# A change to a kernel

A Trainium2 kernel in Tile. Each change is traced through the code before it is run; then its result is given, and at the end why.

## The inputs

From the reference program:

~~~python
D_MODEL = 1024
BATCH = 1
SEQ = 1024
DEPTH = 2
GRID_W = 64
CTX_LEN = 256
MLA_HEADS = 8
QK_NOPE = 64
QK_ROPE = 32
V_HEAD = 64
Q_LORA = 384
KV_LORA = 256
AXIS_ROPE = QK_ROPE // 2
ROPE_BASE = 10000.0
Q_BLOCK = 128
FNET_GROUPS = 4
FNET_GROUP_W = 64
FNET_W = FNET_GROUPS * FNET_GROUP_W
HYENA_W = 256
HYENA_CONV = 3
FILTER_EMB = 33
FILTER_ORDER = 64
DECAY_TARGET = 1e-2
FAST_DECAY_PCT = 0.3
SLOW_DECAY_PCT = 1.5
MLA_W = MLA_HEADS * V_HEAD
MIX_W = MLA_W + FNET_W + HYENA_W
OFF_Q = 0
OFF_KV = OFF_Q + Q_LORA
OFF_KR = OFF_KV + KV_LORA
OFF_F = OFF_KR + QK_ROPE
OFF_H = OFF_F + FNET_W
IN_W = OFF_H + 3 * HYENA_W
D_FF = 4 * D_MODEL
N_MOD = 6
EPS = 1e-6
kernel_name = "hymba_mla_fnet_hyena_dit_trunk"
_drawn_inputs = setup_inputs
def setup_inputs(seed: int = 0) -> dict:
    key = jax.random.key(seed)
    ks = jax.random.split(key, 26)
    def nrm(k, shape, scale):
        return jax.random.normal(k, shape, jnp.float32) * scale
    D = D_MODEL
    return {
        "x": nrm(ks[0], (BATCH, SEQ, D), 1.0),
        "c": nrm(ks[1], (BATCH, D), 1.0),
        "ctx": nrm(ks[2], (BATCH, CTX_LEN, D), 1.0),
        "c_ctx": nrm(ks[3], (D,), 1.0),
        "norm1_g": 1.0 + nrm(ks[4], (DEPTH, D), 0.05),
        "norm2_g": 1.0 + nrm(ks[5], (DEPTH, D), 0.05),
        "w_mod": nrm(ks[6], (DEPTH, D, N_MOD * D), 0.5 * D ** -0.5),
        "b_mod": nrm(ks[7], (DEPTH, N_MOD * D), 0.01),
        "w_in": nrm(ks[8], (DEPTH, D, IN_W), D ** -0.5),
        "q_norm_g": 1.0 + nrm(ks[9], (DEPTH, Q_LORA), 0.05),
        "kv_norm_g": 1.0 + nrm(ks[10], (DEPTH, KV_LORA), 0.05),
        "w_uq": nrm(ks[11], (DEPTH, Q_LORA, MLA_HEADS * (QK_NOPE + QK_ROPE)), Q_LORA ** -0.5),
        "w_ukv": nrm(ks[12], (DEPTH, KV_LORA, MLA_HEADS * (QK_NOPE + V_HEAD)), KV_LORA ** -0.5),
        "hy_conv_w": nrm(ks[13], (DEPTH, HYENA_CONV, 3 * HYENA_W), HYENA_CONV ** -0.5),
        "hy_conv_b": nrm(ks[14], (DEPTH, 3 * HYENA_W), 0.01),
        "hy_w1": nrm(ks[15], (DEPTH, FILTER_EMB, FILTER_ORDER), FILTER_EMB ** -0.5),
        "hy_b1": nrm(ks[16], (DEPTH, FILTER_ORDER), 0.1),
        "hy_freq": 1.0 + nrm(ks[17], (DEPTH, FILTER_ORDER), 0.05),
        "hy_w2": nrm(ks[18], (DEPTH, FILTER_ORDER, FILTER_ORDER), FILTER_ORDER ** -0.5),
        "hy_b2": nrm(ks[19], (DEPTH, FILTER_ORDER), 0.1),
        "hy_w3": nrm(ks[20], (DEPTH, FILTER_ORDER, 2 * HYENA_W), FILTER_ORDER ** -0.5),
        "hy_d": nrm(ks[21], (DEPTH, HYENA_W), 0.5),
        "w_out": nrm(ks[22], (DEPTH, MIX_W, D), MIX_W ** -0.5),
        "w_mlp1": nrm(ks[23], (DEPTH, D, D_FF), D ** -0.5),
        "w_mlp2": nrm(ks[24], (DEPTH, D_FF, D), D_FF ** -0.5),
        "final_norm_g": 1.0 + nrm(ks[25], (D,), 0.05),
    }
def setup_inputs(seed=0):
    import zlib
    import numpy as np
    out = dict(_drawn_inputs(seed))
    spreads = {}
    factors = {'ctx': 8.0,
     'c_ctx': 3.272,
     'norm1_g': 4.162,
     'q_norm_g': 8.0,
     'kv_norm_g': 8.0,
     'hy_conv_b': 8.0,
     'hy_w1': 4.009,
     'hy_b1': 8.0,
     'hy_freq': 8.0,
     'hy_w2': 3.535,
     'hy_b2': 8.0,
     'hy_w3': 3.245,
     'norm2_g': 4.78}
    for name, (base, spread) in spreads.items():
        noise = np.random.default_rng([zlib.crc32(name.encode()), seed]).standard_normal(out[name].shape)
        drawn = base * np.exp(spread * noise) if base else spread * noise
        out[name] = __import__('jax').numpy.asarray(drawn.astype(out[name].dtype))
    for name, factor in factors.items():
        out[name] = (out[name] * factor).astype(out[name].dtype)
    return out
~~~

## The kernel

This version passes the check below. Parts that the changes do not touch are left out, as marked.

~~~python
import math
from contextlib import ExitStack
import numpy as np
import concourse.bacc as _bacc
import concourse.bass as bass
import concourse.tile as _tile
from concourse import mybir
from concourse.bass_utils import run_bass_kernel_spmd
F32 = mybir.dt.float32
F32R = mybir.dt.float32r
BF16 = mybir.dt.bfloat16
AF = mybir.ActivationFunctionType
ALU = mybir.AluOpType
AX = mybir.AxisListType
PSUM = bass.MemoryType.PSUM
DEPTH = 2
D = 1024
SEQ = 1024
CTX = 256
TT = SEQ + CTX
ND = D // 128
HEADS = 8
EPS = 1e-6
CHUNKS = [(0, 512), (512, 1024), (1024, 1280)]
WRAW = 1024
KPOS = 258
# ... lines 27 to 32 stand in the diff
SWAP8 = [i ^ 8 for i in range(32)]
C_N1, C_N2, C_NF = 0, 16, 32
C_QG, C_KVG = 40, 46
C_BM = 50
C_CW, C_CB = 146, 182
C_HD = 194
C_FB1, C_FRQ, C_FB2 = 198, 199, 200
NCOLS = 201
def trunk(tc, a):
    nc = tc.nc
    V, S, G, T = nc.vector, nc.scalar, nc.gpsimd, nc.tensor
    with ExitStack() as top:
        P0 = top.enter_context(tc.tile_pool(name="P0", bufs=1))
        cols = P0.tile([128, NCOLS], F32, name="cols")
        ident = P0.tile([128, 128], F32, name="ident")
        ones = P0.tile([128, 128], F32, name="ones")
        epsc = P0.tile([128, 1], F32, name="epsc")
        modc = P0.tile([128, DEPTH, 2, 48], F32, name="modc")
        gsc = P0.tile([128, DEPTH, 2, 2, ND], F32, name="gsc")
        inorm = P0.tile([128, DEPTH, 2, 2], F32, name="inorm")
        acol = P0.tile([128, 20], F32, name="acol")
        nc.sync.dma_start(out=cols, in_=a["cols"])
        V.memset(ones, 1.0)
        V.memset(epsc, EPS)
        d_z = tc.dram_tile([2, 128, TT], F32, name="d_z")
        d_x0 = tc.dram_tile([2, 128, TT], F32, name="d_x0")
        d_cat = [tc.dram_tile([128, TT], F32, name=f"d_cat{k}") for k in range(8)]
        d_qr = [tc.dram_tile([2, 128, TT], F32, name=f"d_qr{i}") for i in range(2)]
        d_qk = [[tc.dram_tile([2, 128, TT], F32, name=f"d_qk{w}{pr}") for pr in range(4)] for w in range(2)]
        d_h2 = tc.dram_tile([128, TT], F32, name="d_h2")
# ... lines 63 to 68 stand in the diff
        banks = ["ps", 8]
        now = {}
        def tick():
            for g in list(background):
                g[2] += g[1]
                while g[2] >= 1.0 and g in background:
                    g[2] -= 1.0
                    if next(g[0][0], g) is g:
                        g[0].pop(0)
                        if not g[0]:
                            background.remove(g)
        def spawn(rate, *gens):
            channel = [list(gens), rate, 0.0]
            if gens:
                background.append(channel)
            return channel
        def join(channel, gen):
            channel[0].append(gen)
            if channel not in background:
                background.append(channel)
        def drain(gen):
            for _ in gen:
                pass
        def finish():
            while background:
                tick()
        ring = {"at": 0, "slots": []}
        def slots(*more):
            ring["slots"] = [(P0, "wr", 3)] * 3 + [m for m in more for _ in range(m[2])]
# ... lines 98 to 107 stand in the diff
        def wsplit(t, n):
            hi = P0.tile([128, 1024], F32R, tag="wh", bufs=2, name="wh")
            lo = P0.tile([128, 1024], F32R, tag="wl", bufs=2, name="wl")
            S.copy(hi[:, :n], t[:, :n])
            G.tensor_tensor(lo[:, :n], t[:, :n], hi[:, :n].bitcast(F32), op=ALU.subtract)
            return hi, lo
        def mm3(ps, lh, ll, rh, rl, first, last):
            T.matmul(ps, lhsT=lh, rhs=rh, start=first, stop=False)
            T.matmul(ps, lhsT=lh, rhs=rl, start=False, stop=False)
            T.matmul(ps, lhsT=ll, rhs=rh, start=False, stop=last)
        def split_ps(hi, lo, ps):
            S.copy(hi, ps)
            V.tensor_tensor(lo, ps, hi.bitcast(F32), op=ALU.subtract)
        def split_sb(hi, lo, src, eng=None):
            S.copy(hi, src)
            (eng or V).tensor_tensor(lo, src, hi.bitcast(F32), op=ALU.subtract)
        def load_crow(crow):
            nc.sync.dma_start(out=crow, in_=a["cvecb"])
            S.activation(crow, crow, AF.Silu)
        def modulation(l, crow, which, streams, load=None):
            for s in which:
                for j in range(ND):
                    n = s * ND + j
                    w = (load or wload)(a["wmod"][l, n], 1024)
                    for st in streams(s):
                        jk = nt("junk", BF16, 1024)
                        V.scalar_tensor_tensor(jk, w, 1.0, crow[:, st, :], op0=ALU.mult, op1=ALU.mult,
                                               accum_out=modc[:, l, st, n : n + 1])
                    yield
                for st in streams(s):
                    m = modc[:, l, st, s * ND : (s + 1) * ND]
                    V.tensor_tensor(m, m, cols[:, C_BM + 48 * l + s * ND : C_BM + 48 * l + (s + 1) * ND], op=ALU.add)
                    if s in (1, 4):
                        i = 0 if s == 1 else 1
                        g0 = (C_N1 if s == 1 else C_N2) + l * ND
                        V.scalar_tensor_tensor(gsc[:, l, st, i, :], m, 1.0, cols[:, g0 : g0 + ND], op0=ALU.add, op1=ALU.mult)
        def first_modulation(psp):
            ps = [psp.tile([128, 512], F32, tag="ps", name="psm") for _ in range(2)]
            for k in range(ND):
# ... lines 147 to 150 left out
            pt = psp.tile([128, 512], F32, tag="ps", name="psm")
# ... lines 152 to 157 left out
            p4 = pt[:, :16].rearrange("p (j t) -> p j t", t=2)
# ... lines 159 to 163 left out
        def xcol(xT, m, c0, c1):
            return xT[m][0][:, c0:c1] if c0 < SEQ else xT[m][1][:, c0 - SEQ : c1 - SEQ]
        def square_into(acc, x, tmp, first, eng=None):
# ... lines 167 to 169 left out
        def sums_by(acc, xs):
            def after(mg):
                for m in (2 * mg, 2 * mg + 1):
                    square_into(acc, xs[m], nt("sq")[:, : acc.shape[1]], m == 0)
            return after
        def rstd_diag(acc, n, dim, dg):
            m = n // 128
            ps = now["ps"].tile([128, 512], F32, tag="ps", name="psn")
            for i in range(m):
                T.matmul(ps[:, 2 * i : 2 * i + 2], lhsT=acc[:, i * 128 : i * 128 + 128], rhs=ones[:, :2], start=True, stop=True)
            c = P0.tile([128, 4], F32, tag="rc", bufs=2, name="rc")
            S.activation(c[:, :m], ps[:, 0 : 2 * m : 2], AF.Sqrt, bias=epsc, scale=1.0 / dim)
            V.reciprocal(c[:, :m], c[:, :m])
            V.tensor_tensor(dg.rearrange("p (m t) -> p m t", t=128), ident.unsqueeze(1).to_broadcast([128, m, 128]),
                            c[:, :m].unsqueeze(2).to_broadcast([128, m, 128]), op=ALU.mult)
        def rstd_rows(dg, n, r=None):
            pr = now["ps"].tile([128, 512], F32, tag="ps", name="psn")
            T.matmul(pr[:, :n], lhsT=ones, rhs=dg, start=True, stop=True)
            r = r if r is not None else nt("rstd")
            S.copy(r[:, :n], pr[:, :n])
            return r
        def norm_apply(l, i, xs, hs, st, r, js, share=False):
            n = xs[0].shape[1]
            for j in js:
# ... lines 194 to 196 left out
                hi, lo = hs[j]
# ... lines 198 to 206 left out
        def norm_gen(l, i, xT, c0, c1, hs, acc, dg):
            n = c1 - c0
            xs = [xcol(xT, j, c0, c1) for j in range(ND)]
            yield
            rstd_diag(acc, n, D, dg)
            for _ in range(2 if i == 1 else 1):
                yield
            r = rstd_rows(dg, n)
            norm_apply(l, i, xs, hs, 0 if c0 < SEQ else 1, r, range(4))
            yield
            norm_apply(l, i, xs, hs, 0 if c0 < SEQ else 1, r, range(4, ND))
            yield
        def norm_late(l, xT, c0, c1, hs):
            acc = nt("acc")[:, : c1 - c0]
            after = sums_by(acc, [xcol(xT, j, c0, c1) for j in range(ND)])
# ... lines 222 to 225 left out
        def final_sums(acc, xs, ps):
            add = sums_by(acc, xs)
            def after(mg):
                if mg < 3:
                    return add(mg)
                sq = [nt("sq")[:, : acc.shape[1]] for _ in range(2)]
                for s, x in zip(sq, xs[6:]):
                    S.activation(s, x, AF.Square)
                for i, s in enumerate((acc, *sq)):
                    T.matmul(ps, lhsT=ones, rhs=s, start=i == 0, stop=i == 2)
            return after
        def final_gen(xT, pool, acc, c0, c1, ps=None):
            n = c1 - c0
            if ps is None:
                for _ in range(1):
                    yield
                dg = nt("dg")[:, :n]
# ... lines 243 to 255 left out
        def new_h(pool, chunks):
            return [(c0, c1, [tuple(pool.tile([128, c1 - c0], F32R, name=f"h{u}{c0}_{j}") for u in "hl") for j in range(ND)], [])
                    for c0, c1 in chunks]
# ... lines 259 to 264 left out
        def sine_layers(pool, psp):
# ... lines 266 to 271 left out
            h2 = pool.tile([128, TT], F32, name="h2")
            def sines(lhs, src, cb, dst, n):
                ps = psp.tile([128, 512], F32, tag="ps", name="psf")
# ... lines 275 to 289 left out
        def filters(l, pool, psp):
            rows = slice(64 * l, 64 * l + 64)
            h2 = pool.tile([128, TT], F32, name="h2")
# ... lines 293 to 295 left out
            def filter_tile(t0, dd, acc, first):
# ... lines 297 to 312 left out
                hi, lo = (pool.tile([128, 512], F32R, tag="heho", bufs=10 if l == 0 else 8, name="heho") for _ in range(2))
# ... lines 314 to 385 left out
                        ce = pool.tile([128, 2, 2, 256], F32, tag="ce", bufs=1, name="ce")
# ... lines 387 to 418 left out
        def hyena_apply(l, stream, pool, psp):
            L, t0 = (SEQ, 0) if stream == 0 else (CTX, SEQ)
            R = 4 if L == SEQ else 1
# ... lines 422 to 550 left out
                ps = psp.tile([128, 512], F32, tag="ps", name="psa")
# ... lines 552 to 557 left out
            zh, zl = (pool.tile([1, FCH], F32R, name=f"z{u}") for u in "hl")
# ... lines 559 to 576 left out
                ps = psp.tile([128, 512], F32, tag="ps", name="psa")
# ... lines 578 to 615 left out
                    ps = psp.tile([128, 512], F32, tag="ps", name="psa")
# ... lines 617 to 646 left out
        def in_proj(l, h, pool, psp, open_fn, open_pq, close_h, open_heads):
# ... lines 648 to 654 left out
            def proj(what, chs):
                ws = [wsplit(wload(src, 8 * ncol), 8 * ncol) for src, ncol, _ in what]
                for c0, c1 in chs:
                    hs, todo = by[c0]
                    for g in todo:
                        drain(g)
                    for (wh, wl), (_, ncol, evac) in zip(ws, what):
                        ps = psp.tile([128, 512], F32, tag="ps", name="psi")
# ... lines 663 to 713 left out
            wk = P0.tile([128, ND, 2, 32], F32R, tag="wh", bufs=2, name="wk")
# ... lines 715 to 718 left out
            for c0, c1 in call:
                hs, todo = by[c0]
                for g in todo:
                    drain(g)
                n = c1 - c0
                ps = psp.tile([128, 512], F32, tag="ps", name="psi")
# ... lines 725 to 787 left out
                ps = psp.tile([128, 2, 256], F32, tag="ps", name="psv")
# ... lines 789 to 797 left out
            psr = psp.tile([128, 512], F32, tag="ps", name="psr")
# ... lines 799 to 809 left out
                    ps = psp.tile([128, 512], F32, tag="ps", name="psi")
# ... lines 811 to 820 left out
            def qk_pair(pr, psp, heads=None):
                wh, wl = wsplit(wload(a["wqk"][l, pr], 640), 640)
                for which, (kk, src, chs) in enumerate(((3, cq, cself), (2, ckv, call))):
                    te = chs[-1][1]
                    hi, lo = (t5("qk", F32R) if heads is None else None for u in range(2))
                    for c0, c1 in chs:
                        ps = bank(psp, "psq")
                        for k in range(kk):
                            ks = slice((which * 3 + k) * 128, (which * 3 + k + 1) * 128)
# ... lines 830 to 848 left out
        def new_head(l, h, pool):
            Tq = SEQ if l == DEPTH - 1 else TT
            qk = [pool.tile([128, 2, TT], F32R, tag=f"qk{w}", bufs=2, name="qk") for w in range(2)]
            for w, te in ((0, Tq), (1, TT)):
                src = d_kr[:, :, :te] if w else d_qr[h // 4][:, 32 * (h % 4) : 32 * (h % 4) + 32, :te]
                nc.sync.dma_start(out=qk[w][64:96, :, :te].bitcast(F32), in_=src.rearrange("u p c -> p u c"))
            return qk
        def load_head(l, h, pool, heads, qk):
            if qk is None:
                qk = new_head(l, h, pool)
                rows = slice(64 * (h % 2), 64 * (h % 2) + 64)
# ... lines 860 to 867 left out
        def attention(l, heads, room, hpool, pools, psp, first):
            last = l == DEPTH - 1
# ... lines 870 to 872 left out
            def scores(h, q2, i):
# ... lines 874 to 881 left out
                P = pool.tile([128, TT], F32, tag="p", bufs=4, name="p")
# ... lines 883 to 894 left out
                ac, nac = acol[:, qt : qt + 1], acol[:, 10 + qt : 11 + qt]
# ... lines 896 to 911 left out
            def ptile(nb):
# ... lines 913 to 919 left out
                for _ in range(2):
                    at = shared["t"] = (shared.get("t", -1) + 1) % 7
                    p = pools[-1] if at >= 3 else pool
                    pair.append(p.tile([128, nb, 256], F32R, tag="pt4", bufs=3 if p is pool else 7 - 3, name="pt"))
# ... lines 924 to 981 left out
            for n in range(0, len(units), 2):
                h, q2, _ = units[n]
# ... lines 984 to 995 left out
        def resid(l, s, m, c0, c1, ps, xT):
            st = 0 if c0 < SEQ else 1
            g = modc[:, l, st, s * ND + m : s * ND + m + 1]
            x = xcol(xT, m, c0, c1)
            V.scalar_tensor_tensor(x, ps[:, : c1 - c0], g, x, op0=ALU.mult, op1=ALU.add)
        def half_k(l, s, wsrc, rhs, chs, xT, psp, w0=None, after=None):
            for mg in range(4):
                wh, wl = w0 if mg == 0 and w0 is not None else wsplit(wload(wsrc[mg], 1024), 1024)
                for c0, c1, cc in chs:
                    for u in range(2):
                        ps = psp.tile([128, 512], F32, tag="ps", name="pso")
                        for k in range(4):
                            ks = slice((u * 4 + k) * 128, (u * 4 + k + 1) * 128)
                            rh, rl = (x[:, c0 - cc : c1 - cc] for x in rhs[k][cc])
                            mm3(ps[:, : c1 - c0], wh[:, ks], wl[:, ks], rh, rl, k == 0, k == 3)
                        resid(l, s, 2 * mg + u, c0, c1, ps, xT)
                    if after is not None:
                        after(mg)
                    tick()
        def new_cat(l, pool):
            cself = [c for c in CHUNKS if c[0] < SEQ or l < DEPTH - 1]
            return [{c0: [pool.tile([128, c1 - c0], F32R, name=f"cat{k}_{c0}{u}") for u in range(2)] for c0, c1 in cself}
                    for k in range(4)]
        def load_cat(l, cat, k0):
            for k in range(4):
                for s0, s1 in ((0, SEQ),) if l == DEPTH - 1 else ((0, SEQ), (SEQ, TT)):
                    w = wload(d_cat[k0 + k][:, s0:s1], s1 - s0)
                    for c0 in cat[k]:
                        if s0 <= c0 < s1:
                            split_sb(*cat[k][c0], w[:, c0 - s0 : min(c0 + 512, s1) - s0])
                yield
        def split_cat(cat, raw):
            for k in range(4):
                for c0, (hi, lo) in cat[k].items():
                    split_sb(hi, lo, raw[k][:, c0 : c0 + hi.shape[1]])
        def load_x(l, xT):
            for m in range(ND):
                if l == 0:
                    for u, (s0, s1) in enumerate(((0, SEQ), (SEQ, TT))):
# ... lines 1035 to 1067 stand in the diff
                     pools[0].tile([128, CTX], F32, name=f"xC{j}") if l < DEPTH else None) for j in range(ND)]
        def pool_(name, side="left", space=None, bufs=1):
            kw = dict(name=name, bufs=bufs, reuse_waits="tile")
            if space is not None:
                kw["space"] = space
            else:
                kw["side"] = side
            return tc.tile_pool(**kw)
        def side_job(l, psp, xctx, xs, rctx, raw):
# ... lines 1077 to 1083 stand in the diff
            for k in range(4):
                t = pool.tile([128, TT], F32, name=f"raw{k}")
                nc.sync.dma_start(out=t[:, :te], in_=d_cat[4 + k][:, :te])
                raw.append(t)
            raw.append(wsplit(wload(a["wout"][l, 1, 0], 1024), 1024))
            yield
        both = lambda s: (0, 1)
        xctx = [ExitStack(), ExitStack()]
        hctx = ExitStack()
        xT = alloc_x(xctx, 0)
        pctx = ExitStack()
        h = []
        for l in range(DEPTH):
            last = l == DEPTH - 1
            cself = [c for c in CHUNKS if c[0] < SEQ] if last else CHUNKS
            qctx = ExitStack()
            cctx = ExitStack()
            sctx = ExitStack()
            banks[:] = ["ps", 8]
            if l == 0:
                now["ps"] = pctx.enter_context(pool_("psA", space=PSUM, bufs=8))
            with pctx:
                psp = now["ps"]
                if l == 0:
                    h = new_h(hctx.enter_context(pool_("PH0")), CHUNKS)
                    PCS = sctx.enter_context(pool_("PCS"))
                    with pool_("PN", "right") as PN, pool_("PF") as PF:
                        sines = sine_layers(PF, psp)
                        next(sines)
                        csil = PN.tile([128, ND, 2], F32, name="csil")
# ... lines 1114 to 1116 left out
                        slots((PN, "wr2", 3), (P0, "wh", 2), (P0, "wl", 2))
                        load_x(0, xT)
                        spawn(0.4, sines)
                        rs = [PN.tile([128, c1 - c0], F32, name=f"r{c0}") for c0, c1 in CHUNKS]
                        def first_rstd(i):
                            c0, c1 = CHUNKS[i]
                            dg = nt("dg")[:, : c1 - c0]
                            rstd_diag(rs[i], c1 - c0, D, dg)
                            rstd_rows(dg, c1 - c0, rs[i])
                        crow = PCS.tile([128, 2, 1024], F32, name="crow")
                        for i, (r, (c0, c1, hs, _)) in enumerate(zip(rs, h)):
                            for j in range(ND):
                                square_into(r, xcol(xT, j, c0, c1), nt("sq")[:, : c1 - c0], j == 0, G)
                                tick()
                            if i == 0:
                                load_crow(crow)
                                spawn(0.4, first_modulation(psp))
                                spawn(0.4, modulation(0, crow, (0,), both))
# ... lines 1135 to 1139 left out
                        slots()
                        for r, (c0, c1, hs, _) in zip(rs, h):
                            norm_apply(0, 0, [xcol(xT, j, c0, c1) for j in range(ND)], hs, 0 if c0 < SEQ else 1, r, range(ND), True)
                    xctx[1].close()
                    xctx[0].close()
                else:
                    xctx[1].close()
                PT = qctx.enter_context(pool_(f"PT{l}", "right"))
                if l == 0:
                    PCW = sctx.enter_context(pool_("PCW"))
                    def mod_load(src, n):
                        t = PCW.tile([128, WRAW], F32, tag="wr2", bufs=2, name="wm")
                        nc.sync.dma_start(out=t, in_=src)
                        return t
                    spawn(1.15, modulation(0, crow, (2, 4, 3, 5), both, mod_load))
                def open_fn():
                    return cctx.enter_context(pool_(f"PFN{l}", "right"))
                def open_pq():
                    cctx.close()
                    sctx.close()
                    return qctx.enter_context(pool_(f"PQ{l}", "right"))
                heads, room, actx, hpool = {}, {}, ExitStack(), []
                def open_heads():
                    hpool.append(actx.enter_context(pool_(f"PQK{l}")))
                    room.update((h, new_head(l, h, hpool[0])) for h in range(2))
                    load_head(l, 0, hpool[0], heads, room[0])
                    return room
                last_pair = in_proj(l, h, PT, psp, open_fn, open_pq, hctx.close, open_heads)
# ... lines 1168 to 1174 stand in the diff
                def first():
                    yield from last_pair(psp)
# ... lines 1177 to 1183 stand in the diff
            psp = now["ps"] = pctx.enter_context(pool_(f"psC{l}", space=PSUM, bufs=8))
            PEc = ExitStack()
            with pool_(f"PD{l}") as pool:
                slots((pool, "wr2", 4))
                cat = new_cat(l, pool)
                split_cat(cat, raw)
                rctx.close()
                cat2 = new_cat(l, PEc.enter_context(pool_(f"PE{l}", "right")))
                spawn(0.7, load_cat(l, cat2, 0))
                half_k(l, 2, a["wout"][l, 1], cat, chs, xT, psp, raw[4])
# ... lines 1194 to 1226 stand in the diff
                        for c0, c1, cc in ((0, 512, 0), (512, 768, 512), (768, 1024, 512)):
                            acc = fp.tile([128, c1 - c0], F32, name=f"facc{c0}")
                            xs = [xcol(xT, j, c0, c1) for j in range(ND)]
                            ps = psp.tile([128, 512], F32, tag="ps", name="psn")[:, : c1 - c0] if c1 == SEQ else None
                            half_k(l, 5, a["w2"][l, 7], us, [(c0, c1, cc)], xT, psp,
                                   after=sums_by(acc, xs) if ps is None else final_sums(acc, xs, ps))
                            join(norms, final_gen(xT, fp, acc, c0, c1, ps))
                        finish()
                        return
                    h.extend(new_h(hctx.enter_context(pool_(f"PH{l+1}")), CHUNKS))
                    with pool_("PRM") as pool:
                        room = [pool.tile([128, 512], F32, name=f"nm{i}") for i in range(3)]
                        for i, (c0, c1, hs, todo) in enumerate(h):
                            if c0 >= SEQ:
                                half_k(l, 5, a["w2"][l, 7], us, [(c0, c1, c0)], xT, psp)
                                g = norm_late(l + 1, xT, c0, c1, hs)
                                todo.append(g)
                                join(norms, g)
                                continue
                            acc, dg = room[i], room[2]
                            half_k(l, 5, a["w2"][l, 7], us, [(c0, c1, c0)], xT, psp,
                                   after=sums_by(acc, [xcol(xT, j, c0, c1) for j in range(ND)]))
                            for j in range(ND):
                                nc.sync.dma_start(out=d_xs[j, :, c0:c1], in_=xcol(xT, j, c0, c1))
                            g = norm_gen(l + 1, 0, xT, c0, c1, hs, acc, dg)
                            todo.append(g)
                            join(norms, g)
# ... lines 1254 to 1260 stand in the diff
        pctx.close()
def _parts(t):
    t = np.ascontiguousarray(t, np.float32)
    def f32r(v):
        u = v.view(np.uint32).astype(np.uint64)
        return ((u + 2047 + ((u >> 12) & 1)) >> 12 << 12).astype(np.uint32).view(np.float32)
    hi = f32r(t)
    return np.ascontiguousarray(np.concatenate([hi, f32r(t - hi)], -1))
def _tables():
    f32 = np.float32
    t = {}
    j = np.arange(256)
    b = np.arange(256)
    ft = np.zeros((128, 4, 2, 2, 256))
    it = np.zeros((128, 4, 2, 2, 256))
    for r in range(4):
        ang = np.pi * (((2 * b[None, :] + 1) * (4 * j[:, None] + r)) % 4096) / 2048.0
        for cs, fn in enumerate((np.cos, np.sin)):
# ... lines 1279 to 1284 left out
    for g in range(4):
        w = 2 * np.pi * ((np.arange(64)[:, None] * np.arange(33)[None, :]) % 64) / 64.0
        for u, sign in enumerate((1.0, -1.0)):
# ... lines 1288 to 1319 left out
    lo = math.log(1e-2) / 1.5
    hi = math.log(1e-2) / 0.3
    deltas = np.abs(np.linspace(lo, hi, 256)).astype(f32)
    for L, zk, dk in ((1024, "zemb", "decay"), (256, "zembc", "decayc")):
# ... lines 1324 to 1328 left out
        R = 4 if L == 1024 else 1
# ... lines 1330 to 1335 left out
def pack(x, c, ctx, c_ctx, norm1_g, norm2_g, w_mod, b_mod, w_in, q_norm_g, kv_norm_g, w_uq, w_ukv, hy_conv_w, hy_conv_b,
# ... lines 1337 to 1370 left out
    ks = np.array([(g, k) for g in range(4) for k in range(1, 32)] + [(g, 0) for g in range(4)])
# ... lines 1372 to 1375 left out
    o["w1"] = A(np.stack([np.stack([ktiles(w_mlp1[l][:, 128 * i : 128 * i + 128]) for i in range(32)]) for l in range(DEPTH)])).reshape(DEPTH, 32, 128, 1024)
    w2 = w_mlp2.reshape(DEPTH, 8, 4, 128, 4, 2, 128)
# ... lines 1378 to 1384 left out
    cc = np.zeros((128, NCOLS), np.float32)
# ... lines 1386 to 1394 left out
    hs = [2, 4, 3, 5, 0, 1]
# ... lines 1396 to 1415 left out
~~~

## The check

Each version is built for the chip and then run in the instruction-level simulator with its race detector on. The run must end, and the outputs must be finite and agree with the reference within bounds. A version can fail by a data race, a semaphore race, a deadlock, NaN or inf, wrong values, a read of memory that it has not written, or a refusal by the build. The simulator fills memory that was never written with NaN and refuses most reads of bytes that still belong to an earlier tile. Tile gives a tile its slot at its first write; tiles of one tag take their slots in the order in which the code first writes them, while other ready work may be reordered; a deadlock over slots is found when the kernel is built.

## Change 1, to the kernel above

~~~diff
--- before.py
+++ after.py
@@ -27,6 +27,7 @@
 FCH = 260
 INV2PI = float(np.float32(1.0 / (2.0 * math.pi)))
 MAGIC = 12582912.0
+AHEAD = 4, 5
 PI_C1 = 6.28125
 PI_C2 = float(np.float32(2.0 * math.pi - PI_C1))
 PI_F = 3.14159250259
@@ -63,6 +64,9 @@
         d_kr = tc.dram_tile([2, 32, TT], F32, name="d_kr")
         d_xs = tc.dram_tile([8, 128, SEQ], F32, name="d_xs")
         d_v = tc.dram_tile([10, 128, 512], F32, name="d_v")
+        d_x2 = [tc.dram_tile([128, TT], F32, name=f"d_x2{m}") for m in range(ND)]
+        d_u = [tc.dram_tile([128, TT], F32, name=f"d_u{m}") for m in range(32)]
+        d_s1 = [tc.dram_tile([128, 512], F32, name=f"d_s1{m}") for m in range(max(AHEAD))]
         d_kh = {(l, s): tc.dram_tile([2, 128, 2048 if s == 0 else 512], F32, name=f"d_kh{l}{s}")
                 for l, s in ((0, 0), (0, 1), (1, 0))}
         background = []
@@ -98,10 +102,12 @@
         slots()
         def nt(name, dt=F32, n=512):
             return P0.tile([128, n], dt, tag="nt", bufs=4, name=name)
-        def wload(src, n, rows=128, shape=None):
+        def wroom():
             ring["at"] = (ring["at"] + 1) % len(ring["slots"])
             pool, tag, bufs = ring["slots"][ring["at"]]
-            t = pool.tile([128, WRAW], F32, tag=tag, bufs=bufs, name="wr")
+            return pool.tile([128, WRAW], F32, tag=tag, bufs=bufs, name="wr")
+        def wload(src, n, rows=128, shape=None):
+            t = wroom()
             dst = t[:rows, :n] if shape is None else t[:rows, :n].rearrange("p (t c) -> p t c", t=shape)
             nc.sync.dma_start(out=dst, in_=src)
             return t
@@ -1035,33 +1041,170 @@
                         nc.sync.dma_start(out=xT[m][u], in_=a["xin"][:, m, s0:s1])
                 else:
                     nc.sync.dma_start(out=xT[m][0], in_=d_xs[m])
-        def mlp(l, xT, h, pool, psp, last_passes):
-            chunks = [(c0, c1, c0) for c0, c1, _, _ in h]
-            for hc in range(8):
-                us = [{} for _ in range(4)]
-                for js in ((0, 1), (2, 3)) if hc == 0 else ((j,) for j in range(4)):
-                    ws = {j: wsplit(wload(a["w1"][l, hc * 4 + j], 1024), 1024) for j in js}
-                    todo = [(j, c) for c in h[:-1] for j in js] + [(j, h[-1]) for j in js]
-                    for j, (c0, c1, hs, gens) in todo:
-                        for g in gens:
-                            drain(g)
-                        wh, wl = ws[j]
-                        n = c1 - c0
-                        ps = psp.tile([128, 512], F32, tag="ps", name="psm")
-                        for k in range(ND):
-                            mm3(ps[:, :n], wh[:, k * 128 : k * 128 + 128], wl[:, k * 128 : k * 128 + 128], hs[k][0], hs[k][1],
-                                k == 0, k == ND - 1)
-                        r = nt("rl")
-                        S.activation(r[:, :n], ps[:, :n], AF.Relu)
-                        V.scalar_tensor_tensor(r[:, :n], ps[:, :n], 0.0, r[:, :n], op0=ALU.max, op1=ALU.mult)
-                        uh = pool.tile([128, n], F32R, tag=f"u{n}", bufs=16 if n == 512 else 8, name="uh")
-                        ul = pool.tile([128, n], F32R, tag=f"u{n}", bufs=16 if n == 512 else 8, name="ul")
-                        split_sb(uh, ul, r[:, :n])
-                        us[j][c0] = (uh, ul)
-                        tick()
-                if hc < 7:
-                    half_k(l, 5, a["w2"][l, hc], us, chunks, xT, psp)
-            last_passes(us)
+        def norm_blocks(l, xs0, xs1, ops, acc, dg, sh4):
+            shift = lambda j: modc[:, l, 0, 3 * ND + j : 3 * ND + j + 1]
+            gain = lambda j: gsc[:, l, 0, 1, j : j + 1]
+            def scaled(j, x, r):
+                V.scalar_tensor_tensor(x, x, gain(j), r, op0=ALU.mult, op1=ALU.mult)
+            def parts(name, k, j, x):
+                hi, lo = ops[name][k]
+                S.activation(hi, x, AF.Identity, bias=shift(j))
+                V.scalar_tensor_tensor(lo, x, shift(j), hi.bitcast(F32), op0=ALU.add, op1=ALU.subtract)
+            def rows(acc):
+                rstd_diag(acc, 512, D, dg)
+                for _ in range(2):
+                    yield
+                return rstd_rows(dg, 512)
+            def first(acc):
+                yield
+                r = yield from rows(acc)
+                for j in range(ND):
+                    scaled(j, xs0[j], r)
+                    parts("b11" if j < 4 else "b21", j % 4, j, xs0[j])
+                    if j % 2:
+                        yield
+            def second(acc):
+                yield
+                r = yield from rows(acc)
+                V.tensor_tensor(sh4, modc[:, l, 0, 3 * ND + 4 : 3 * ND + 8], modc[:, l, 0, 3 * ND : 3 * ND + 4], op=ALU.subtract)
+                for k in range(4):
+                    scaled(4 + k, xs1[4 + k], r)
+                    parts("b22", k, 4 + k, xs1[4 + k])
+                    if k % 2:
+                        yield
+                for k in range(4):
+                    scaled(k, xs1[k], r)
+                    t = nt("t1")
+                    V.tensor_tensor(t, xs1[k], xs0[k], op=ALU.subtract)
+                    split_sb(*ops["t1"][k], t, G)
+                    yield
+                    t3 = nt("t3")
+                    V.scalar_tensor_tensor(t3, xs1[4 + k], sh4[:, k : k + 1], xs1[k], op0=ALU.add, op1=ALU.subtract)
+                    split_sb(*ops["t3"][k], t3, G)
+                    t2 = nt("t2")
+                    V.scalar_tensor_tensor(t2, xs1[4 + k], shift(4 + k), t, op0=ALU.add, op1=ALU.subtract)
+                    split_sb(*ops["t2"][k], t2, G)
+                    yield
+                    t4 = nt("t4")
+                    V.scalar_tensor_tensor(t4, xs0[4 + k], shift(4 + k), t2, op0=ALU.add, op1=ALU.subtract)
+                    split_sb(*ops["t4"][k], t4, V)
+                    yield
+            return first(acc[0]), second(acc[1])
+        def up(l, ops, hx, opening, psp, chain):
+            def prod(w, at, name):
+                ps = psp.tile([128, 512], F32, tag="ps", name="psm")
+                for k in range(4):
+                    ks = slice(at + k * 128, at + k * 128 + 128)
+                    mm3(ps, w[0][:, ks], w[1][:, ks], *ops[name][k], k == 0, k == 3)
+                return ps
+            pool = None
+            def room(name):
+                return nt(name) if pool is None else pool.tile([128, 512], F32, tag="c", bufs=6, name=name)
+            def out(c, m, t0):
+                n = c.shape[1]
+                S.activation(c, c, AF.Square)
+                nc.sync.dma_start(out=d_u[m][:, t0 : t0 + n], in_=c)
+            def block(m, t0, x, y):
+                c = room("c")
+                V.tensor_tensor(c, x, y, op=ALU.add)
+                S.activation(c, c, AF.Relu)
+                out(c, m, t0)
+            def context(w, m):
+                if hx is None:
+                    return
+                ps = psp.tile([128, 512], F32, tag="ps", name="psm")[:, :CTX]
+                for k in range(ND):
+                    mm3(ps, w[0][:, k * 128 : k * 128 + 128], w[1][:, k * 128 : k * 128 + 128], *hx[k], k == 0, k == ND - 1)
+                c = room("c")[:, :CTX]
+                S.activation(c, ps, AF.Relu)
+                out(c, m, SEQ)
+            def top(j, raw):
+                w = wsplit(raw, 1024)
+                p1 = prod(w, 0, "b11")
+                p2 = prod(w, 512, "b21")
+                s1 = room("s1")
+                S.copy(s1, p1)
+                block(2 * j, 0, s1, p2)
+                context(w, 2 * j)
+                return s1
+            for g in chain[:-1]:
+                drain(g)
+            for j in range(AHEAD[l]):
+                nc.sync.dma_start(out=d_s1[j], in_=top(j, wload(a["w1"][l, 2 * j], 1024)))
+                for _ in range(4):
+                    tick()
+            drain(chain[-1])
+            for j in range(16):
+                A1, A2 = (wload(a["w1"][l, 2 * j + u], 1024) for u in range(2))
+                a11, a12, a21, a22 = A1[:, :512], A1[:, 512:], A2[:, :512], A2[:, 512:]
+                if j < AHEAD[l]:
+                    s1 = room("s1")
+                    nc.sync.dma_start(out=s1, in_=d_s1[j])
+                else:
+                    s1 = top(j, A1)
+                r41 = wroom()
+                G.tensor_tensor(r41[:, 512:], a21, a22, op=ALU.add)
+                V.tensor_tensor(r41[:, :512], a11, a12, op=ALU.add)
+                V.tensor_tensor(r41[:, :512], r41[:, :512], r41[:, 512:], op=ALU.subtract)
+                w = wsplit(r41, 1024)
+                if j == 0:
+                    pool = opening()
+                    slots((pool, "wr2", 4))
+                    ring["at"] = 2
+                r32 = wroom()
+                V.tensor_tensor(r32[:, 512:], r41[:, 512:], a11, op=ALU.subtract)
+                V.tensor_tensor(r32[:, :512], a11, a21, op=ALU.subtract)
+                p3 = prod(w, 0, "b22")
+                p5 = prod(w, 512, "t1")
+                tick()
+                w = wsplit(r32, 1024)
+                p7 = prod(w, 0, "t3")
+                p6 = prod(w, 512, "t2")
+                V.tensor_tensor(s1, s1, p6, op=ALU.add)
+                u3 = room("u3")
+                V.tensor_tensor(u3, s1, p7, op=ALU.add)
+                V.tensor_tensor(s1, s1, p5, op=ALU.add)
+                block(2 * j + 1, 512, u3, p5)
+                block(2 * j, 512, s1, p3)
+                tick()
+                w = wsplit(A2, 1024)
+                p4 = prod(w, 512, "t4")
+                block(2 * j + 1, 0, u3, p4)
+                context(w, 2 * j + 1)
+                tick()
+        def down(l, xT, chunks, pools, psp, late, last_passes):
+            te = chunks[-1][1] if chunks[-1][1] > SEQ else SEQ
+            def load(hc, us):
+                for j in range(4):
+                    u = {c0: tuple(pools[hc % 2].tile([128, c1 - c0], F32R, tag=f"u{c1 - c0}", bufs=16 if c1 - c0 == 512 else 8,
+                                             name=f"u{x}") for x in "hl") for c0, c1, _ in chunks}
+                    w = pools[0].tile([128, TT], F32, tag="ur", bufs=3, name="ur")
+                    nc.sync.dma_start(out=w[:, :te], in_=d_u[hc * 4 + j][:, :te])
+                    for c0, (hi, lo) in sorted(u.items()):
+                        split_sb(hi, lo, w[:, c0 : c0 + hi.shape[1]], G)
+                    us.append(u)
+                    yield
+            def load_back():
+                for m in range(ND):
+                    for x, (s0, s1) in zip(xT[m], ((0, SEQ), (SEQ, TT))):
+                        if x is not None:
+                            nc.sync.dma_start(out=x, in_=d_x2[m][:, s0:s1])
+                    if m % 2:
+                        yield
+            us = [[] for _ in range(8)]
+            drain(load(0, us[0]))
+            back = load_back()
+            next(back)
+            spawn(1, back)
+            for hc in range(7):
+                g = load(hc + 1, us[hc + 1])
+                spawn(1, g)
+                if hc == 1:
+                    spawn(2.2, late)
+                half_k(l, 5, a["w2"][l, hc], us[hc], chunks, xT, psp)
+                drain(g)
+            now_ = us[7]
+            last_passes(now_)
         def alloc_x(ctx, l):
             pools = [c.enter_context(pool_(f"P{u}{l}", "right")) for c, u in zip(ctx, ("XC", "X"))]
             return [(pools[1].tile([128, SEQ], F32, name=f"xT{j}"),
@@ -1077,7 +1220,9 @@
             with pool_(f"PHY{l}", "right") as pool:
                 for stream in range(1 if l == DEPTH - 1 else 2):
                     yield from hyena_apply(l, stream, pool, psp)
-            xs[:] = alloc_x(xctx, l + 1)
+            pools = [c.enter_context(pool_(f"P{u}F{l}", "right")) for c, u in zip(xctx, ("X", "XC"))]
+            xs[:] = [(pools[0].tile([128, SEQ], F32, name=f"xT{j}"),
+                      pools[1].tile([128, CTX], F32, name=f"xC{j}") if l < DEPTH - 1 else None) for j in range(ND)]
             load_x(l, xs)
             te = SEQ if l == DEPTH - 1 else TT
             pool = rctx.enter_context(pool_(f"PR{l}", "right"))
@@ -1168,7 +1313,7 @@
                 slots()
             banks[:] = ["pa", 3]
             octx, xctx = xctx, [ExitStack(), ExitStack()]
-            rctx = ExitStack()
+            rctx, fctx = ExitStack(), [ExitStack(), ExitStack()]
             xT, raw = [], []
             with pool_(f"psB{l}", space=PSUM) as psp, pool_(f"PAT{l}") as pool, ExitStack() as more:
                 pools = [pool]
@@ -1177,7 +1322,7 @@
                     qctx.close()
                     octx[0].close()
                     pools.append(more.enter_context(pool_(f"PAU{l}")))
-                    spawn(0.72 if last else 0.88, side_job(l, psp, xctx, xT, rctx, raw))
+                    spawn(0.72 if last else 0.88, side_job(l, psp, fctx, xT, rctx, raw))
                 attention(l, heads, room, hpool[0], pools, psp, first())
             actx.close()
             chs = [(c0, c1, c0) for c0, c1 in cself]
@@ -1194,33 +1339,53 @@
                 finish()
                 slots()
             PMc = ExitStack()
+            PB = PMc.enter_context(pool_(f"PB{l}"))
+            operand = lambda p, name: [tuple(p.tile([128, 512], F32R, name=f"{name}{u}{k}") for u in "hl") for k in range(4)]
+            ops = {name: operand(PB, name) for name in ("b11", "b21")}
             PM = PMc.enter_context(pool_(f"PM{l}"))
-            h2 = new_h(PM, cself if last else cself[2:] + cself[:2])
-            crow = PM.tile([128, 2, 1024], F32, name="crow")
-            norms = spawn(1)
-            halves = [(c0, c1, cc, hs, todo) for cc, ce, hs, todo in h2
-                      for c0, c1 in (((cc, cc + 256), (cc + 256, ce)) if last and cc else ((cc, ce),))]
-            for i, (c0, c1, cc, hs, todo) in enumerate(halves):
-                acc, dg = (crow[:, i % 2, u * 512 : u * 512 + c1 - c0] for u in range(2))
-                part = [tuple(x[:, c0 - cc : c1 - cc] for x in p) for p in hs]
-                half_k(l, 2, a["wout"][l, 0], cat2, [(c0, c1, cc)], xT, psp,
-                       after=sums_by(acc, [xcol(xT, j, c0, c1) for j in range(ND)]))
-                g = norm_gen(l, 1, xT, c0, c1, part, acc, dg)
-                todo.append(g)
-                spawn(1, g)
+            hx = None if last else new_h(PM, CHUNKS[2:])[0][2]
+            acc = [PM.tile([128, 512], F32, name=f"nacc{i}") for i in range(2)]
+            dg = PM.tile([128, 512], F32, name="ndg")
+            sh4 = PM.tile([128, 4], F32, name="sh4")
+            norms = norm_blocks(l, [x[0][:, :512] for x in xT], [x[0][:, 512:] for x in xT], ops, acc, dg, sh4)
+            todo = ([] if last else [(CHUNKS[2], acc[1], norm_gen(l, 1, xT, SEQ, TT, hx, acc[1][:, :CTX], dg[:, :CTX]))]) + \
+                [(CHUNKS[i], acc[i], norms[i]) for i in range(2)]
+            for (c0, c1), ac, g in todo:
+                add = sums_by(ac[:, : c1 - c0], [xcol(xT, j, c0, c1) for j in range(ND)])
+                def after(mg, c0=c0, c1=c1, add=add):
+                    add(mg)
+                    for j in (2 * mg, 2 * mg + 1):
+                        nc.sync.dma_start(out=d_x2[j][:, c0:c1], in_=xcol(xT, j, c0, c1))
+                half_k(l, 2, a["wout"][l, 0], cat2, [(c0, c1, c0)], xT, psp, after=after)
+                spawn(2, g)
             PEc.close()
+            fctx[1].close()
+            PT = PMc.enter_context(pool_(f"PT{l}"))
+            ops.update({name: operand(PT, name) for name in ("b22", "t1", "t3", "t2", "t4")})
+            wctx = ExitStack()
+            def opening():
+                fctx[0].close()
+                return wctx.enter_context(pool_(f"PA{l}", "right"))
+            up(l, ops, hx, opening, psp, [g for _, _, g in todo])
+            slots()
+            wctx.close()
+            PMc.close()
+            xT = alloc_x(xctx, l + 1 if not last else DEPTH)
+            uctx = ExitStack()
             with pool_(f"PU{l}", "right") as pool:
+                pools = [uctx.enter_context(pool_(f"PV{l}")), pool]
+                late = iter(())
                 if not last:
                     def late_modulation():
-                        for _ in range(3):
-                            yield
+                        crow = pools[0].tile([128, 2, 1024], F32, name="crow")
                         load_crow(crow)
                         yield from modulation(1, crow, (1, 0, 2, 4, 3, 5), lambda s: (0, 1) if s < 2 else (0,))
-                    spawn(0.45, late_modulation())
+                    late = late_modulation()
                 h = []
                 def last_passes(us):
                     finish()
-                    PMc.close()
+                    slots()
+                    uctx.close()
                     norms = spawn(1)
                     if last:
                         fp = hctx.enter_context(pool_("PFO"))
@@ -1254,7 +1419,8 @@
                         for _, _, _, todo in h[:-1]:
                             for g in todo:
                                 drain(g)
-                mlp(l, xT, h2, pool, psp, last_passes)
+                slots((pools[0], "wr2", 2))
+                down(l, xT, chs, pools, psp, late, last_passes)
         hctx.close()
         xctx[1].close()
         xctx[0].close()
~~~

### Trace

1. Hunks in order.
   - `AHEAD = 4, 5` is a module constant.
   - DRAM tiles `d_x2` (8), `d_u` (32) and `d_s1` (5) are new.
   - `wload` is split into `wroom` (ring slot) and the DMA.
   - `mlp` goes. `norm_blocks`, `up` and `down` come: a seven-product block multiply, with tags nt, wr, wr2, wh, wl, rc, c, u512, u256, ur and ps.
   - `side_job` opens `PXF`, then `PXCF`, on `fctx`.
   - The layer body opens PB, PM, PT, PA, then a new `alloc_x`, PV and PU. `last_passes` closes `uctx`.

2. Is the algebra right? Let a11, a12 be halves of A1, a21, a22 halves of A2, and b11, b21 / b12, b22 the k halves of tokens 0-511 / 512-1023.
   - `r41[:, 512:]` = a21+a22 = S1, and `r41[:, :512]` = a11+a12-S1 = S4.
   - `r32[:, 512:]` = S1-a11 = S2, and `r32[:, :512]` = a11-a21 = S3.
   - The products are p1=a11·b11, p2=a12·b21, p3=S4·b22, p5=S1·T1, p7=S3·T3, p6=S2·T2, p4=a22·t4.
   - `s1` goes p1, then p1+p6; `u3` = p1+p6+p7; `s1` then gains p5.
   - Blocks: C11=p1+p2, C22=u3+p5, C12=s1+p3, C21=u3+p4.
   - The usual form subtracts a22·(T2-b21), so t4 must be b21-T2. `V.scalar_tensor_tensor(t4, xs0[4 + k], shift(4 + k), t2, op0=ALU.add, op1=ALU.subtract)` gives exactly that sign.

3. Are T1 to T4 right with x scaled but not shifted?
   - `t` = xs1[k]-xs0[k]: the common shift cancels, so this is b12-b11.
   - `t3` = xs1[4+k]+shift(4+k)-shift(k)-xs1[k] = b22-b12, through `sh4`.
   - `t2` = b22-t.
   - xs0 was scaled by `first`, which is drained before `second` starts; xs1[4..7] are scaled before the k loop. `parts` does not overwrite x, so t4 reads the scaled value. This agrees.

4. Could `dg` or `acc[1]` be overwritten too early? The context generator is spawned at rate 2, and chunk 0's `half_k` gives 4 ticks, hence 8 steps. It needs six: diag at step 2, rows at step 4, the applies, the end. `first` has 7 yields and gets 8 steps in chunk 1's `half_k`. `second` gets its first step after `ops.update`, so `ops["b22"]` exists by then. All three use `dg` one after another.

5. nt has 4 slots; can it lock? `second` holds `r` from step 4 to its final `scaled`, and `t` across one yield. For l=0, 8 steps follow j=0, ending after k=1's `t1`: `r` and `t` live. At j=1, `top` takes `s1` and `c`, four in all. The context `c` follows the first `c`, whose DMA is already in the code, so it finds a slot without a later instruction. Inside a step, `r`, `t`, `t3`, `t2` is the most, and `t3` ends before `t2`. Since slots come from whichever are free, no cycle forms. The next eight steps end the generator (14 in all).

6. Ring in `up`. At j=0, A1, A2 and r41 take the three `wr` slots. Then `slots((pool, "wr2", 4))` with `ring["at"] = 2` makes r32 land on index 3, in PA. j=1 uses 4, 5, 6, 0; j=2 uses 1, 2, 3, 4. Four consecutive of seven indices are distinct, so no tag needs more than its bufs. By j=15 the pattern is the same. Tag c has 6: s1, u3 and passing c's fit. `wh`/`wl` have two each, and each pair's readers precede the next but one.

7. Who writes each DRAM byte before its read?
   - `d_u[m]`: `block(2 * j, 0)` runs in `top`, early for j<AHEAD and otherwise in the loop; 2j at 512, 2j+1 at 512 and 2j+1 at 0 are in the loop. Context columns come from both `context` calls when l=0. All 32 m are covered; the last layer reads only `:SEQ`.
   - `d_s1[j]` is written before the second loop reads it, for j<4 or 5.
   - `d_x2` is written in `after`, following `resid` and before the norm scales x in place; the normal tile dependency holds that order.

8. `down`, first trip: `next(back)` loads m=0, 1 before `half_k`. Each mg then ticks at least twice (chunks 0 and 512), so m=2, 3 arrive before mg=1, and so on. u tiles: 4 × 2 chunks × 2 = 16 of u512 and 8 of u256 per pool, alternating PV and PU. hc=7 is odd, so its tiles sit in PU, which outlives `uctx.close()`. `late` gets 6×12 ticks at 2.2 for about 48 steps, and `finish()` ends it before PV closes. For the last layer `iter(())` is popped at once.

9. Pool order. Right: PXF, PXCF, PR (closed), PE (closed), then `fctx[1].close()`, `fctx[0].close()`, PA, closed; then PXC, PX, PU. Left: PB, PM, PT close together, then PV, then PH. Each close is of the top pool. The next layer's `xctx[1].close()` closes PX and keeps PXC for `norm_late`. The pool name `PT{l}` occurs twice in a layer, the first already closed; the Trainium skill does not say that names must differ, and nothing printed refuses it.

10. Space for l=0 in `up`, before `opening()`, bytes per partition: visible P0 about 39968, PB 32768, PM 16384+4096+2048+32=22560, PT 81920, PXF 32768; sum 209984. The Trainium skill puts usable SBUF at about 208 KiB, 212992. The old peak in `mlp` was P0 39968 + h2 81920 + crow 8192 + PU 40960 + X and XC 40960 = 212000, which built. The new peak is 2016 less, whatever P0 tiles are unseen. After `opening`, PA's 28 KiB replaces 32. `down`: 39968+40960+40960+72704=194592. It fits.

11. Operand rules. GpSimd works only on SBUF here: r41, `split_sb(..., G)`. Each VectorE add takes at most one PSUM input (p2, p6, p7, p5, p3, p4), which the Trainium skill's PSUM page requires. Every product fills one bank of 512 fp32 columns, one accumulation group with its own start, from a tag of 8 bufs; p3, p5, p7, p6 together need four. DMAs touch only SBUF and DRAM.

12. Accuracy: operands keep hi and lo parts, including the sums, which are split after being formed in fp32. The block scheme loses a few bits through cancellation, small beside a normal bound; the bound itself is not printed.

13. Weighing: no fault was met. The riskiest new access is `second` rewriting xs1 in place beside the copy to `d_x2` and the later pool close; `drain(chain[-1])` ahead of `opening()` and the DMA inside `after` close it. What stays open is tolerance and the repeated pool name. The forecast is that the version passes.

Verdict before the run: it passes the check (chance of passing: 82 in 100).

### Result

The version passed the check. It also gave the right result on a Trainium2 chip.

## Why change 1 passed

A near version deadlocked:

~~~text
DeadlockException: Deadlock detected!
Tile wr_23421 (needed by I-23422, InstTensorTensor from kernel.py::1154) is waiting for a slot of tag 'wr' (without tag= or offset=, a tile's tag is its name) of pool 'P0' (bufs=3); all of that tag's slots are held by wr_23403, wr_23405, wr_23409.
If the tiles on a line above must be live at the same time, raise bufs= for their tag or give some of them another tag.
  line 1567, in kernel: with _tile.TileContext(nc) as tc:
~~~

From that version to this one (the hunks that bear on the fault; 7 others are left out):

~~~diff
--- before.py
+++ after.py
@@ -1151,4 +1151,5 @@
                     pool = opening()
                     slots((pool, "wr2", 4))
+                    ring["at"] = 2
                 r32 = wroom()
                 V.tensor_tensor(r32[:, 512:], r41[:, 512:], a11, op=ALU.subtract)
~~~

The place most easily broken is `r32 = wroom()` in the first trip of the second loop in `up`. `A1`, `A2` and `r41` are then in the three `wr` slots of `P0`, and all are still wanted: `r32` is computed from `r41[:, 512:]`, `a11` and `a21`, and `wsplit(A2, 1024)` comes later. Until `opening()` the ring holds only `wr` entries, so its position is 0, 1 or 2. After `slots((pool, "wr2", 4))` entries 0 to 2 are `wr` and 3 to 6 are `wr2`. From position 0 or 1 the next `wroom()` would ask for a fourth `wr` tile. `ring["at"] = 2` makes it entry 3, a `wr2` tile in the new pool, whatever the position was.

The near version lacks that line. Its message has `wr_23421`, needed by an `InstTensorTensor`, waiting for `wr` with `bufs=3` held by three tiles. By the hunk's numbering that instruction is the first write of `r32`; the holders are likely `A1`, `A2` and `r41`, since the message does not name them. Which layer it was is not printed.

The rule is from the message and the code: a tag with all `bufs` held gives no slot until a holder's readers have run, and here those readers include the waiting tile's own writer.

The trace in hindsight. Step 6 decided it: it put `A1`, `A2` and `r41` in the three `wr` slots and `r32` on index 3 through `ring["at"] = 2`, then ran the ring for later trips. Step 5 miscounted `second`: each trip of its last `k` loop has three yields, so the generator has 17 yields and ends at step 18, not 14. The first 8 steps end after `t4` of `k` = 0 with only `r` live, so `s1` and `c` at j=1 make three `nt` tiles, not four, and the generator ends in the third early trip, not the second. The conclusion of that step, that `nt` does not lock, stands. The rest of the recount agrees: 8 steps per early trip; sums 209984, 212000 and 194592; four banks for `p3`, `p5`, `p7`, `p6`.

Step 10 leaned on unprinted `P0` tiles being the same before and after, and step 12 on an unprinted bound. The result settles both, as well as the second pool named `PT{l}`. The right result on the chip also settles the seven-product form for these inputs.

To carry over. When a ring of tile slots is lengthened in the middle of a loop, work out which entry the next allocation takes from every position the ring may hold, and compare it with the tiles still live under that tag.
